# A change to a kernel

A Trainium2 kernel in raw Bass. Each change is traced through the code before it is run; then its result is given, and at the end why.

## The inputs

From the reference program:

~~~python
D_MODEL = 1024
BATCH = 1
SEQ = 256
DEPTH = 1
N_MIXERS = 2
MLSTM_HEADS = 4
MLSTM_DK = 128
MLSTM_DV = D_MODEL // MLSTM_HEADS
MLSTM_CHUNK = 128
QK_WIDTH = MLSTM_HEADS * MLSTM_DK
V_WIDTH = MLSTM_HEADS * MLSTM_DV
N_GATE_COLS = 4 * MLSTM_HEADS
MLSTM_IN_WIDTH = 2 * QK_WIDTH + 2 * V_WIDTH + N_GATE_COLS
FORGET_BIAS = 3.0
POOL_WINDOWS = (2, 4, 8, 16)
POOL_GROUPS = len(POOL_WINDOWS)
POOL_GROUP_WIDTH = D_MODEL // POOL_GROUPS
D_FF = 4 * D_MODEL
PLE_DIM = 256
N_MLSTM_LAYERS = (DEPTH + N_MIXERS - 1) // N_MIXERS
N_POOL_LAYERS = DEPTH // N_MIXERS
EPS = 1e-6
CHUNK = 64
Q_BLOCK = 128
FOX_HEADS = 8
FOX_HEAD_DIM = 64
FOX_WIDTH = FOX_HEADS * FOX_HEAD_DIM
RWKV_HEADS = 8
RWKV_HEAD_DIM = 64
RWKV_WIDTH = RWKV_HEADS * RWKV_HEAD_DIM
W_LORA = 64
A_LORA = 64
G_LORA = 128
GN_EPS = 64e-5
PEER_HEADS = 8
PEER_N_KEYS = 128
PEER_N_EXPERTS = PEER_N_KEYS * PEER_N_KEYS
PEER_HALF = 128
PEER_TOPK = 16
PEER_TOKEN_BLOCK = 128
DN_ALPHA = (2 * DEPTH) ** 0.25
LN_EPS = 1e-5
def setup_inputs(seed=0):
    out = dict(first_inputs(seed))
    for name, value in second_inputs(seed + 1).items():
        if name != "x":
            out[name + "_2"] = value
    return out
def setup_inputs(seed=0):
    import zlib
    import numpy as np
    out = dict(_drawn_inputs(seed))
    spreads = {}
    factors = {'norm_ple': 5.877,
     'ple_gate_b': 26.945,
     'fox_f_bias_2': 38.144,
     'rwkv_w2_2': 8.0,
     'rwkv_k_k_2': 37.732,
     'rwkv_k_a_2': 3.901,
     'rwkv_ln_g_2': 4.872,
     'rwkv_ln_b_2': 33.527,
     'ln1_b_2': 3.963,
     'ln2_b_2': 5.682}
    for name, (base, spread) in spreads.items():
        noise = np.random.default_rng([zlib.crc32(name.encode()), seed]).standard_normal(out[name].shape)
        drawn = base * np.exp(spread * noise) if base else spread * noise
        out[name] = __import__('jax').numpy.asarray(drawn.astype(out[name].dtype))
    for name, factor in factors.items():
        out[name] = (out[name] * factor).astype(out[name].dtype)
    return out
~~~

## The kernel

This version passes the check below. Parts that the changes do not touch are left out, as marked.

~~~python
from contextlib import ExitStack
import concourse.bass as bass
from concourse import mybir
ALU = mybir.AluOpType
ACT = mybir.ActivationFunctionType
F32 = mybir.dt.float32
F32R = mybir.dt.float32r
BF16 = mybir.dt.bfloat16
U32 = mybir.dt.uint32
AX_X = mybir.AxisListType.X
P = 128
S = 256
NT = S // P
D = 1024
KC = D // P
# ... lines 16 to 19 left out
MH, MDK, MDV = 4, 128, 256
FH, FD = 8, 64
RH, RN = 8, 64
CH_T = 64
NCH = S // CH_T
NPAIR = RH // 2
# ... lines 26 to 37 left out
FIRST = {}
_at = 0
for _name, _n in COUNTS:
    FIRST[_name] = _at
# ... lines 42 to 48 left out
    VEC[_name] = _at
    _at += _n
# ... lines 51 to 57 stand in the diff
    ("P0", "I", "T0", False, -1),
    ("T0", "P0", "P1", False, 0), ("P0", "T0", "T1", False, 0),
# ... lines 60 to 69 left out
def bass_blocks(nc, weights, x_in, p_in, vec_in, rows_in, gate_w_in, lora_in, mb_in, fb_in, out, rest_dram, x2_dram):
    with ExitStack() as ctx:
        base = 16512
        slab = ctx.enter_context(nc.sbuf_tensor("slab", [P, 53208], F32))
        def at(name, shape, dt, offset):
            return nc.alloc_sbuf_tensor_at(name, shape, dt, offset=base + offset)
        H = at("H", [P, NT, D], F32, 0)
        XH = at("XH", [P, KC, S], F32R, 8192)
        XL = at("XL", [P, KC, S], F32R, 16384)
# ... lines 79 to 93 left out
        A0 = 81664
        M0 = A0 + 114688
        mask_m = at("mask_m", [P, 2, 2, S], F32, M0)
        fpt = at("fpt", [P, 2, 384], F32, M0)
        mask_f = at("mask_f", [P, S], F32, M0 + 4096)
        mask_r = at("mask_r", [P, P], F32, M0 + 5120)
        blk_ones = at("blk_ones", [P, P], F32, M0 + 5632)
        blk16 = at("blk16", [P, 64], F32, M0 + 6144)
        resets = at("resets", [P, D], BF16, M0 + 6400)
        sel4 = at("sel4", [MH, MH, P], F32, M0 + 8448)
        sel8 = at("sel8", [FH, FH, P], F32, M0 + 10496)
        eye = at("eye", [P, CH_T], F32, M0 + 14592)
        neg_diag = at("neg_diag", [P, CH_T], F32, M0 + 14848)
        neg_off = at("neg_off", [P, CH_T], F32, M0 + 15104)
        head_of = at("head_of", [P, NPAIR, RH], F32, M0 + 15360)
        XS = at("XS", [P, NT, D], F32, A0)
        LNS = at("LNS", [P, NT, D], F32, A0 + 8192)
        qkT = at("qkT", [P, 2 * MH, S], F32, A0 + 8192)
        v1 = at("v1", [P, NT, MH, MDV + 1], F32, A0 + 16384)
        og = at("og", [P, NT, D], F32, A0 + 24640)
        hacc = at("hacc", [P, NT, D], F32, A0 + 32832)
# ... lines 115 to 120 stand in the diff
        GWH = at("GWH", [P, KC, 24], F32R, A0 + 62208)
# ... lines 122 to 130 left out
        SGP = at("SGP", [P, NT, D], F32, A0 + 88064)
# ... lines 132 to 140 left out
        fqk = at("fqk", [P, 8, S], F32, A0)
# ... lines 142 to 147 stand in the diff
        PK = at("PK", [P, NCH, 2, NPAIR, P], F32, A0 + 57344)
        BKT = at("BKT", [P, NCH, NPAIR, P], F32, A0 + 73728)
        UV = at("UV", [P, NCH, NPAIR, P], F32, A0 + 81920)
# ... lines 151 to 159 left out
        rn8 = at("rn8", [RH, S], F32, A0 + 69632)
        T = [at(f"T{k}", [P, 4, S], F32, A0 + 57344 + 4096 * k) for k in range(8)]
        GG = at("GG", [P, 4, S], F32, A0 + 104448)
        BON = at("BON", [P, 4, S], F32, A0 + 108544)
# ... lines 164 to 172 left out
        S2 = at("S2", [P, NPAIR, P], F32, A0 + 47104)
# ... lines 174 to 203 left out
        PS = ctx.enter_context(nc.psum_tensor("PS", [P, 8, 512], F32))
        iota_ps = PS[:, 3, S:S + P]
        sems = {}
        def sem(name):
            if name not in sems:
                sems[name] = ctx.enter_context(nc.semaphore(name))
            return sems[name]
# ... lines 211 to 218 left out
            return x.rearrange("p c (n t) -> p (c n) t", t=CH_T)
# ... lines 220 to 226 stand in the diff
        @block.sync
# ... lines 228 to 245 left out
        def _(pool):
            made = sem("pool_made")
            count = [0]
            def link(ins):
                count[0] += 1
                ins.then_inc(made, 1)
                pool.wait_ge(made, count[0])
            def keep(view, pattern, base, cm, op, fill=0.0):
                link(nc.gpsimd.affine_select(out=view, in_=view, compare_op=op, fill=fill, base=base,
                                             pattern=pattern, channel_multiplier=cm))
            link(nc.gpsimd.memset(ident[:, :], 1.0))
            keep(ident[:, :], [[-1, P]], 0, 1, ALU.is_equal)
            nc.gpsimd.memset(ones_row[:, :], 1.0).then_inc(sem("ident_ready"), 1)
            link(nc.gpsimd.memset(sel4[:, :, :], 1.0))
            keep(sel4[:, :, :], [[-1, MH], [0, P]], 0, 1, ALU.is_equal)
            link(nc.gpsimd.memset(sel8[:, :, :], 1.0))
            keep(sel8[:, :, :], [[-1, FH], [0, P]], 0, 1, ALU.is_equal)
            link(nc.gpsimd.memset(mask_m[:, :, :, :], 1.0))
            for sb in range(NT):
                keep(mask_m[:, 0, sb, :], [[1, S]], -sb * P, -1, ALU.is_ge)
# ... lines 266 to 290 left out
            def split_low(n, slot):
                pool.wait_ge(w_hi, n + 1)
                nc.gpsimd.tensor_tensor(WL[:, slot, :], RAW[:, slot, :], plain(WH[:, slot, :]),
                                        ALU.subtract).then_inc(w_lo, 1)
# ... lines 295 to 301 left out
        def _(act):
# ... lines 303 to 311 left out
            def feed(last):
                while feed_at[0] <= min(last + RING - 1, N_ITEMS - 1):
                    n = feed_at[0]
                    split_high(n, n % RING, n + 1 - RING if n >= RING else None)
                    feed_at[0] += 1
# ... lines 317 to 326 left out
            def root(src, dst, msem):
                act.wait_ge(sem("ms_ready"), msem)
                A(dst, src, ACT.Sqrt).then_inc(sem("sq_ready"), 1)
# ... lines 330 to 337 left out
            def evac_high(r, gain, chunks=range(KC)):
                for c in chunks:
                    act.wait_ge(sem("tr_ready"), 4 * r + c // 2 + 1)
                    src = PS[:, 4 + c // 2, (c % 2) * S:(c % 2 + 1) * S]
                    A(XH[:, c, :], src, ACT.Copy, scale=col(gain, c) if gain else 1.0).then_inc(sem("xh_ready"), 1)
# ... lines 343 to 359 left out
            act.wait_ge(sem("m_ready"), 1)
# ... lines 361 to 447 left out
            for m in range(RW_CHUNKS):
# ... lines 449 to 463 left out
                if m == 6:
                    for c in range(4):
# ... lines 466 to 481 stand in the diff
            for h2 in range(2):
                rows = slice(64 * h2, 64 * h2 + 64)
                last = nc.scalar.copy(part(VZ[rows], 1 - h2), chunked(SH[rows, V_AT:V_AT + 4, :]))
            last.then_inc(sem("vz_ready"), 1)
            def by_token(n):
                act.wait_ge(sem("tok_mm"), n + 1)
                dst = UV[:, n] if n < NCH else BKT[:, n - NCH]
                nc.scalar.copy(dst.rearrange("p q n -> p (q n)"), PS[:, 7, :]).then_inc(sem("tok_ready"), 1)
# ... lines 490 to 502 stand in the diff
                    last.then_inc(sem("lnb_ready"), 1)
# ... lines 504 to 509 stand in the diff
            act.wait_ge(sem("f_act"), 1)
            A(fr[:, 1, :], fr[:, 1, :], ACT.Exp, scale=-1.0).then_inc(sem("f_act"), 1)
            act.wait_ge(sem("f_act"), 2)
            A(fr[:, 1, :], fr[:, 1, :], ACT.Ln, bias=eps_c[0:FH, 0:1]).then_inc(sem("f_act"), 1)
            feed(FIRST["fox_v"] + 3)
            def gate_out(g):
                used(FIRST["gates"] + 4 * g + 3)
                for t in range(NT):
                    last = A(SG[:, t, g * 512:(g + 1) * 512], PS[:, GATE_BANK[g] + t, :], ACT.Sigmoid)
                last.then_inc(sem("gate_out"), 1)
            def f_exp(h):
# ... lines 521 to 525 left out
                A(PS[:, b, P:384], fp[:, h % 2, P:384], ACT.Exp, bias=ST[:, s0 + 3:s0 + 4], scale=FD ** -0.5,
                  accum_out=ST[:, s0 + 5:s0 + 6]).then_inc(sem("fexp_ready"), 1)
            def f_pt(h):
                act.wait_ge(sem("fpt_mm"), h + 1)
                if h >= 2:
# ... lines 531 to 539 stand in the diff
                    continue
                for half in range(2):
                    act.wait_ge(sem(f"inv_mm{half}"), k + 1)
# ... lines 543 to 558 stand in the diff
                                   PS[:, 1, 0:S].rearrange("p (q t) -> p q t", q=NPAIR)).then_inc(sem("yt_ready"), 1)
                f_pt(h)
                if h % 2 == 0:
                    act.wait_ge(sem("u_mm"), c + 1)
                    for h2 in range(2):
                        rows = slice(64 * h2, 64 * h2 + 64)
                        last = nc.scalar.copy(UV[rows, c, :, rows],
                                              PS[rows, h2, S:2 * S].rearrange("p (q n) -> p q n", n=RN))
# ... lines 567 to 576 stand in the diff
            feed(FIRST["p_fox"] + 1)
            for b in range(2):
# ... lines 579 to 700 left out
        def _(pe):
            mm = nc.tensor.matmul
            tp = nc.tensor.transpose
            def transposes(r, src, name, value, scale=None, chunks=range(KC)):
                pe.wait_ge(sem(name), value)
                for c in chunks:
                    for t in range(NT):
                        dst = PS[:, 4 + c // 2, (c % 2) * S + t * P:(c % 2) * S + (t + 1) * P]
                        part = src[:, t, c * P:(c + 1) * P]
                        if scale is None:
                            last = tp(dst, part, ident[:, :])
                        else:
                            last = mm(dst, part, scale[:, t, :], start=True, stop=True)
                    if c % 2:
                        last.then_inc(sem("tr_ready"), 1)
            def activations(r):
                return lambda k: wait("xl_ready", KC * r + k + 1)
# ... lines 718 to 721 left out
            def form_a(first, groups, per_group, xh, xl, bank=lambda g: 2 * (g % 2), free=None, seed=None, ready=None):
                n = first
                for g in range(groups):
                    if free:
                        free(g)
                    if seed:
                        seed(g)
                    for i in range(per_group):
                        if ready and g == 0:
                            ready(i)
                        pe.wait_ge(w_lo, n + 1)
                        for kk in range(2):
                            k = 2 * i + kk
                            wh = WH[:, n % RING, kk * 512:(kk + 1) * 512]
                            wl = WL[:, n % RING, kk * 512:(kk + 1) * 512]
                            for t in range(NT):
                                h, l = xh[:, k, t * P:(t + 1) * P], xl[:, k, t * P:(t + 1) * P]
                                last = split([(h, wh), (h, wl), (l, wh)], PS[:, bank(g) + t, :],
                                             k == 0 and not seed, k == 2 * per_group - 1)
                        last.then_inc(w_used, 1)
                        n += 1
# ... lines 743 to 754 left out
            def wait(name, value):
                if value > 0:
                    pe.wait_ge(sem(name), value)
# ... lines 758 to 776 left out
            form_a(FIRST["v"], 2, 4, XH, XL, bank=lambda g: 2 * g, free=lambda g: wait("gr_ready", 1) if g == 0 else None)
# ... lines 778 to 791 left out
            wait("m_ready", 1)
# ... lines 793 to 802 left out
            def scores(h):
                wait("sm_ready", 2 * h - 2)
                for sb in range(NT):
                    last = mm(PS[:, 4 + h % 2, sb * S:(sb + 1) * S], qkT[:, MH + h, sb * P:(sb + 1) * P],
                              qkT[:, h, :], start=True, stop=True)
                last.then_inc(sem("st_mm"), 1)
# ... lines 809 to 817 stand in the diff
                wait("p_ready", e + 1)
# ... lines 819 to 844 left out
            form_a(FIRST["mix_out"], 2, 4, XH, XL, bank=lambda g: 2 - 2 * g,
                   free=lambda g: wait("fin_done", 8) if g else wait("o_out", 3), ready=mixed_ready)
            transposes(T_MLP, H, "xs_ready", 5, DG)
            form_b(FIRST["w1"], 32, lambda m: PS[:, 4 + m % 4, 0:S], lambda m: wait("relu_ready", m - 3),
                   ready=activations(T_MLP))
            form_a(FIRST["w2"], 2, 16, ZH, ZL, ready=lambda i: wait("zl_ready", 2 * i + 2))
# ... lines 851 to 862 left out
            form_a(FIRST["ple_gate"], 2, 4, XH, XL, seed=bias,
                   ready=lambda i: activations(T_PLE)(2 * i + 1))
            form_a(FIRST["ple"], 2, 1, PTH, PTL, free=lambda g: wait("sgp_out", g + 1))
# ... lines 866 to 882 left out
            def key_sums():
                wait("kksq_ready", 4)
                for c in range(NPAIR):
                    last = mm(PS[0:RH, 7, 0:S], head_of[:, c, :], kk2[:, c, :], start=(c == 0), stop=(c == NPAIR - 1))
                last.then_inc(sem("norm_mm"), 1)
            def key_norms(half):
                wait("rn_ready", 1)
                wait("nk_ready", half)
                for c in range(2):
                    q = 2 * half + c
                    for h2 in range(2):
                        last = mm(PS[64 * h2:64 * h2 + 64, 7, c * S:(c + 1) * S], sel8[:, 2 * q + h2, 0:64], rn8[:, :],
                                  start=True, stop=True)
                last.then_inc(sem("norm_mm"), 1)
            for i in range(RW_CHUNKS):
# ... lines 898 to 908 stand in the diff
                src, c = (VZ, n) if n < NCH else (BK, n - NCH)
                for q in range(NPAIR):
                    last = tp(PS[:, 7, q * P:(q + 1) * P], src[:, q, c, :, :].rearrange("p a t -> p (a t)"), ident[:, :])
                last.then_inc(sem("tok_mm"), 1)
            def r_scores(n):
                wait("pk_ready", n)
                b = 64 * (n % 2)
                for q in range(NPAIR):
                    last = mm(PS[:, 3, q * P:(q + 1) * P], BK[b:b + 64, q, n // 2, :, :].rearrange("p a t -> p (a t)"),
# ... lines 918 to 940 stand in the diff
            form_a(FIRST["fox_v"], 1, 4, XH, XL, bank=lambda g: 4)
            def gate_part(j):
                g, n, k = j // 8, FIRST["gates"] + j // 2, j % 8
                bank = GATE_BANK[g]
                if k == 0:
                    wait(*[("fr_ready", 1), ("fv_ready", 1), ("gate_out", 1), ("gate_out", 3)][g])
                if k % 2 == 0:
                    pe.wait_ge(w_lo, n + 1)
                at_ = (k % 2) * 512
                wh, wl = WH[:, n % RING, at_:at_ + 512], WL[:, n % RING, at_:at_ + 512]
                for t in range(NT):
                    h, l = XH[:, k, t * P:(t + 1) * P], XL[:, k, t * P:(t + 1) * P]
                    last = split([(h, wh), (h, wl), (l, wh)], PS[:, bank + t, :], k == 0, k == 7)
                if k % 2:
                    last.then_inc(w_used, 1)
            def f_scores(h):
                b = 64 * (h % 2)
                wait("fnorm_ready", h)
                for t in range(NT):
# ... lines 960 to 967 stand in the diff
                wait("fpt_ready", h)
# ... lines 969 to 983 left out
            def inverse_step(k, half):
# ... lines 985 to 992 left out
                for u in range(UNITS):
                    unit = UNITS * half + u
                    for h2 in range(2):
                        rows = slice(64 * h2, 64 * h2 + 64)
                        right = eye[rows, :] if b == "I" else inv[b][rows, unit, :]
                        last = mm(PS[rows, 2 * half + h2, u * CH_T:(u + 1) * CH_T], inv[a][rows, unit, :], right,
# ... lines 999 to 1011 stand in the diff
                for q in range(NPAIR):
                    for h2 in range(2):
                        rows = slice(64 * h2, 64 * h2 + 64)
                        dst = PS[rows, 0, q * 64:(q + 1) * 64]
                        if c:
                            mm(dst, CR[:, q, c, 0, :], S2[:, q, rows], start=True, stop=True)
                        last = mm(dst, PK[:, c, h2, q, 0:64], UV[:, c, q, rows], start=(c == 0), stop=True,
                                  skip_group_check=True)
# ... lines 1020 to 1029 left out
            def state_out(c):
                wait("u_ready", c + 1)
                if c < NCH - 1:
# ... lines 1033 to 1041 stand in the diff
                                  start=(c == 0), stop=True, skip_group_check=True)
                last.then_inc(sem("y_mm"), 1)
            for half in range(2):
                wait(f"inv_added{half}", evacuated(len(INVERSE) - 1, True))
            for h in range(FH):
                if h % 2 == 0:
# ... lines 1048 to 1062 stand in the diff
                pe.wait_ge(w_lo, n + 1)
                for kk in range(2):
# ... lines 1065 to 1072 left out
            for b in range(2):
                mm(PS[:, b, :], blk_ones[:, :], YT[:, 2 * b:2 * b + 2, :], start=True, stop=True).then_inc(
# ... lines 1075 to 1077 left out
            for b in range(2):
                wait("ysq_ready", b + 1)
                mm(PS[:, 2 + b, :], blk_ones[:, :], T[0][:, 2 * b:2 * b + 2, :], start=True, stop=True).then_inc(
                    sem("gn_mm"), 1)
            fox_item(1)
            wait("gate_out", 4)
# ... lines 1084 to 1091 stand in the diff
            wait("ql_ready", LISTS)
            for i in range(2):
# ... lines 1094 to 1161 left out
        def _(dve):
# ... lines 1163 to 1165 left out
            def link(ins):
                steps[0] += 1
                ins.then_inc(step, 1)
                dve.wait_ge(step, steps[0])
            def wait(name, value):
                if value > 0:
                    dve.wait_ge(sem(name), value)
            def used(n):
                dve.wait_ge(w_used, n + 1)
            def mean_eps(dst, src, scale, eps):
                V.tensor_scalar(dst, src, scale, eps, ALU.mult, ALU.add).then_inc(sem("ms_ready"), 1)
            def root_mean(r):
# ... lines 1178 to 1181 left out
                V.scalar_tensor_tensor(rs, ST[:, 8 + 2 * r:10 + 2 * r], 1.0 / D, rs, ALU.mult, ALU.add).then_inc(
# ... lines 1183 to 1185 left out
            def normed(r):
# ... lines 1187 to 1190 left out
                last.then_inc(sem("xs_ready"), 1)
            def low_half(r, gain, chunks=range(KC)):
                for c in chunks:
                    wait("xh_ready", 8 * r + c // 2 * 2 + 2)
                    V.scalar_tensor_tensor(XL[:, c, :], PS[:, 4 + c // 2, (c % 2) * S:(c % 2 + 1) * S],
                                           col(gain, c) if gain else 1.0, plain(XH[:, c, :]), ALU.mult,
                                           ALU.subtract).then_inc(sem("xl_ready"), 1)
# ... lines 1198 to 1202 left out
            V.tensor_tensor(GWL[:, :, :], gw[:, :, :], plain(GWH[:, :, :]), ALU.subtract).then_inc(sem("gwl_ready"), 1)
# ... lines 1204 to 1211 left out
            for h2 in range(2):
                rows = slice(64 * h2, 64 * h2 + 64)
                ins = V.tensor_copy(eye[rows, :], ident[rows, rows])
# ... lines 1215 to 1230 left out
            for d in range(2):
                f, i_ = GR[:, 2 * d + 1, :], GR[:, 2 * d, :]
                link(V.scalar_tensor_tensor(GA[:, 0, :], f, 0.0, GA[:, 2 + d, :], ALU.min, ALU.subtract))
                order = slice(None) if d == 0 else slice(None, None, -1)
                link(V.tensor_tensor_scan(GA[:, 2 + d, order], GA[:, 0, order], GA[:, 0, order], 0.0, ALU.add,
                                          ALU.bypass))
# ... lines 1237 to 1243 stand in the diff
                used(FIRST["v"] + 4 * g + 3)
# ... lines 1245 to 1263 left out
            def finish(e):
# ... lines 1265 to 1270 left out
                for t in range(NT):
                    ins = V.tensor_scalar(den[t], raw[t], -1.0, least[t], ALU.mult, ALU.max)
                link(ins)
                for t in range(NT):
                    ins = V.scalar_tensor_tensor(den[t], raw[t], least[t], den[t], ALU.max, ALU.max)
# ... lines 1276 to 1291 left out
            def gated_heads(heads, part):
# ... lines 1293 to 1300 left out
                last.then_inc(sem("xs_ready"), 1)
# ... lines 1302 to 1333 left out
            def z_low(m):
                wait("zh_ready", m + 1)
                V.tensor_tensor(ZL[:, m, :], ZF[:, m % 4, :], plain(ZH[:, m, :]), ALU.subtract).then_inc(
# ... lines 1337 to 1349 left out
            V.tensor_tensor(PTL[:, :, :], PS[:, 0, :].rearrange("p (c s) -> p c s", c=2), plain(PTH[:, :, :]),
                            ALU.subtract).then_inc(sem("ptl_ready"), 1)
            wait("sgp_out", 2)
            for g in range(2):
                used(FIRST["ple"] + g)
                k = slice(g * 512, (g + 1) * 512)
                for t in range(NT):
                    ins = V.tensor_tensor(XS[:, t, k], PS[:, 2 * g + t, :], SGP[:, t, k], ALU.mult)
# ... lines 1358 to 1372 left out
            flat = lambda x: x.rearrange("p c s -> p (c s)")
            def shift(m):
                wait("z_ready", m + 1)
                V.scalar_tensor_tensor(SH[:, m, :], PS[:, 4 + m % 3, 0:S], ST[:, 48 + m:49 + m], Z[:, m % 4, 0:S],
                                       ALU.mult, ALU.add).then_inc(sem("sh_ready"), 1)
# ... lines 1378 to 1389 left out
            for m in range(6):
                shift(m)
            shift(6)
# ... lines 1393 to 1413 stand in the diff
            wait("keys_ready", 2)
            shift(11)
            write_keys(BB, 0)
            shift(12)
# ... lines 1418 to 1424 left out
            V.tensor_tensor(part(CR, 1), chunked(SH[:, R_AT:R_AT + 4, :]), chunked(decays), ALU.mult).then_inc(
# ... lines 1426 to 1440 left out
            def inverse_inputs(half):
                wait("inv_parts", 8 * half + 8)
                units = slice(UNITS * half, UNITS * half + UNITS)
                V.tensor_tensor(MINV[:, units, :], inv["P0"][:, units, :],
                                eye[:, :].unsqueeze(1).broadcast_to([P, UNITS, CH_T]), ALU.add).then_inc(sem("inv_in"), 1)
# ... lines 1446 to 1460 left out
            V.tensor_scalar(fr[:, 0, :], PS[0:FH, 7, 0:S], fbias[:, 0:1], None, ALU.add).then_inc(sem("fr_ready"), 1)
# ... lines 1462 to 1468 stand in the diff
            last.then_inc(sem("fv_ready"), 1)
            def f_max(h):
# ... lines 1471 to 1479 left out
                V.tensor_scalar(ST[:, s0 + 2:s0 + 4], ST[:, s0:s0 + 2], -float(FD) ** -0.5, None, ALU.mult).then_inc(
# ... lines 1481 to 1507 left out
            def yf_low(half):
                wait("yfh_ready", half + 1)
                V.tensor_tensor(flat(YFL[:, 2 * half:2 * half + 2, :]), PS[:, 5, :],
                                flat(plain(YFH[:, 2 * half:2 * half + 2, :])), ALU.subtract).then_inc(sem("yfl_ready"), 1)
# ... lines 1512 to 1522 left out
            for h in range(FH):
                c = h // 2
                if h % 2 == 0:
                    wait("z_mm", c + 1)
                    V.tensor_scalar(ZS[:, :, :].rearrange("p q n -> p (q n)"), PS[:, 0, 0:S], -1.0, None,
# ... lines 1528 to 1538 stand in the diff
                V.scalar_tensor_tensor(two(YC, b), PS[:, b, :], -1.0 / RN, two(YT, b), ALU.mult,
                                       ALU.add).then_inc(sem("yc_ready"), 1)
            yf_low(1)
# ... lines 1542 to 1544 left out
            for b in range(2):
# ... lines 1546 to 1548 left out
                for c in (2 * b, 2 * b + 1):
                    piece = PS[:, 2 + b, (c % 2) * S:(c % 2 + 1) * S]
                    ins = V.scalar_tensor_tensor(piece, piece, col("ln_g", c), BON[:, c, :], ALU.mult, ALU.add)
                link(ins)
                V.tensor_tensor(rstd, rstd, two(GG, b), ALU.mult).then_inc(sem("yr_ready"), 1)
            for b in range(2):
                wait("yrh_ready", b + 1)
                V.tensor_tensor(two(YRL, b), PS[:, 2 + b, :], two(plain(YRH), b), ALU.subtract).then_inc(
                    sem("yrl_ready"), 1)
            for g in range(2):
                used(FIRST["p_fox"] + 2 * g + 1)
                k = slice(g * 512, (g + 1) * 512)
                for t in range(NT):
                    last = V.tensor_tensor(XS[:, t, k], PS[:, 4 + 2 * g + t, :], SG[:, t, k], ALU.mult)
                last.then_inc(sem("pf_out"), 1)
            wait("pf_out", 2)
            for g in range(2):
# ... lines 1566 to 1577 stand in the diff
                s, m, r = ST[:, 80:84], ST[:, 88 + 2 * k:90 + 2 * k], ST[:, 96 + 2 * k:98 + 2 * k]
                wait("h_sum", 2 * k + 2)
                link(V.tensor_tensor(m, s[:, 0:2], s[:, 2:4], ALU.add))
# ... lines 1581 to 1583 left out
                for t in range(NT):
                    ins = V.scalar_tensor_tensor(XS[:, t, :], H[:, t, :], m[:, t:t + 1], gain[:, :], ALU.add, ALU.mult)
# ... lines 1586 to 1590 left out
                for t in range(NT):
                    V.scalar_tensor_tensor(H[:, t, :], XS[:, t, :], r[:, t:t + 1], shift[:, :], ALU.mult,
                                           ALU.add).then_inc(sem(ready), 1)
            layer_norm(0, LG1, LB1, "ln1_landed", "x2_ready")
            low_half(T_X2, None)
            for m in range(LISTS):
                wait("qh_ready", m + 1)
                V.tensor_tensor(QL[:, m, :], PS[:, 4 + m % 4, 0:S], plain(QH[:, m, :]), ALU.subtract).then_inc(
                    sem("ql_ready"), 1)
            wait("u_bank_free", NT)
            for t in range(NT):
                def best(values, top, index, lists, n):
                    for r in range(2):
                        for l in range(lists):
                            ins = V.max(top(l)[:, 8 * r:8 * r + 8], values(l))
                        link(ins)
                        for l in range(lists):
                            ins = V.max_index(index(l)[:, 8 * r:8 * r + 8], top(l)[:, 8 * r:8 * r + 8], values(l))
                        link(ins)
                        if r == 0:
                            for l in range(lists):
                                ins = V.match_replace(values(l), top(l)[:, 0:8], values(l), -3.0e38)
# ... lines 1613 to 1719 left out
def kernel(**inputs):
# ... lines 1721 to 1724 left out
    def form_a(w):
        k, n = w.shape
        return w.reshape(k // 256, 2, P, n // 512, 512).transpose(3, 0, 2, 1, 4).reshape(-1, P, D)
# ... lines 1728 to 1781 left out
~~~

## The check

Each version is built for the chip and then run in the instruction-level simulator with its race detector on. The run must end, and the outputs must be finite and agree with the reference within bounds. A version can fail by a data race, a semaphore race, a deadlock, NaN or inf, wrong values, a read of memory that it has not written, or a refusal by the build. The simulator fills memory that was never written with NaN and refuses most reads of bytes that still belong to an earlier tile.

## Change 1, to the kernel above

~~~diff
--- before.py
+++ after.py
@@ -51,7 +51,9 @@
 N_VEC = _at
 T_MIX, T_HEADS, T_MLP, T_PLE, T_X1, T_MERGED, T_X2 = range(7)
 GATE_BANK = [6, 4, 6, 6]
-GATE0_AT, F0_AT = 8, 10
+GATE_PARTS = [2] * 8 + [1] * 6 + [0]
+GATE_OUT_AT = {3: 0, 8: 1, 14: 2}
+F0_AT = 9
 RW_ORDER = [12, 13, 4, 5, 6, 7, 0, 1, 2, 3, 8, 9, 10, 11]
 LORA_AT, K_AT, R_AT, V_AT = 0, 2, 6, 10
 INVERSE = [
@@ -115,6 +117,8 @@
         WE = at("WE", [P, 2, 2, S], F32, A0 + 41024)
         SM = at("SM", [P, 2, 2, S], F32, A0 + 45120)
         GR = at("GR", [MH, 4, S], F32, A0 + 49216)
+        GRS = at("GRS", [MH, 4, S], F32R, A0 + 49216)
+        sel4r = at("sel4r", [MH, MH, P], F32R, M0 + 8448)
         GA = at("GA", [MH, 8, S], F32, A0 + 53312)
         AT = at("AT", [P, 8, MH], F32, A0 + 61504)
         grow = at("grow", [16, S], F32, A0 + 64512)
@@ -142,6 +146,8 @@
         fv = at("fv", [P, NT, 512], F32, A0 + 32768)
         fp = at("fp", [P, 2, 384], F32, A0 + 36864)
         fr = at("fr", [FH, 3, S], F32, C0 + 4160)
+        frs = at("frs", [FH, 2, 384], F32R, M0 + 6400)
+        sel8r = at("sel8r", [FH, FH, P], F32R, M0 + 10496)
         lora = at("lora", [P, 2, 512], F32, A0 + 24576)
         BK = at("BK", [P, NPAIR, NCH, 2, CH_T], F32, A0 + 40960)
         CR = at("CR", [P, NPAIR, NCH, 2, CH_T], F32, A0 + 49152)
@@ -220,7 +226,7 @@
         def part(x, k):
             return x[:, :, :, k, :].rearrange("p q c t -> p (q c) t")
         def score_bank(h):
-            return 6 if h == 0 else 3
+            return 5 if h == 0 else 3
         def plain(ap):
             return ap.bitcast(F32)
         block = ctx.enter_context(nc.Block())
@@ -466,16 +472,17 @@
                         last = A(four(2)[:, c, :], four(2)[:, c, :], ACT.Sigmoid, bias=col("a0", c))
                     last.then_inc(sem("sig_ready"), 1)
                 if m == 7:
-                    root(rn8[:, :], rn8[:, :], 8)
                     act.wait_ge(sem("sig_ready"), 2)
                     for c in range(4):
                         last = A(UU[:, c, :], four(2)[:, c, :], ACT.Identity, scale=col("k_a", c),
                                  bias=ST[:, 100 + c:101 + c])
                     last.then_inc(sem("scaled_ready"), 1)
                 if m == 8:
+                    root(rn8[:, :], rn8[:, :], 8)
+                if m == 9:
                     act.wait_ge(sem("cum_ready"), 1)
                     A(four(0), cum[:, :, :], ACT.Exp, scale=DECAY).then_inc(sem("growth_ready"), 1)
-                if m == 11:
+                if m == 12:
                     act.wait_ge(sem("keys_ready"), 2)
                     A(four(2), cum[:, :, :], ACT.Exp, scale=-DECAY).then_inc(sem("growth_ready"), 1)
             act.wait_ge(sem("sh_ready"), RW_CHUNKS)
@@ -490,13 +497,14 @@
             for m in range(8):
                 used(FIRST["fox_qk"] + m)
                 nc.scalar.copy(fqk[:, m, :], PS[:, 4 + (RW_CHUNKS + m) % 3, 0:S]).then_inc(sem("fqk_out"), 1)
-                by_token(m)
-                if m == 1:
+                if m:
+                    by_token(m - 1)
+                if m == 2:
                     act.wait_ge(sem("bk_ready"), 1)
                     for c in range(4):
                         last = A(four(0)[:, c, :], SH[:, R_AT + c, :], ACT.Copy, scale=col("r_k", c))
                     last.then_inc(sem("scaled_ready"), 1)
-                if m == 6:
+                if m == 7:
                     act.wait_ge(sem("bon_ready"), 1)
                     for c in range(4):
                         last = A(BON[:, c, :], BON[:, c, :], ACT.Identity, bias=col("ln_b", c))
@@ -504,6 +512,7 @@
             act.wait_ge(sem("lora_mm"), 2)
             nc.scalar.copy(GG[:, :, :].rearrange("p c s -> p (c s)"), PS[:, 0:2, :].rearrange("p b n -> p (b n)")).then_inc(
                 sem("gg_ready"), 1)
+            by_token(7)
             feed(FIRST["fox_v"])
             act.wait_ge(sem("fr_ready"), 1)
             A(fr[:, 1, :], fr[:, 0, :], ACT.Abs).then_inc(sem("f_act"), 1)
@@ -531,9 +540,9 @@
                     act.wait_ge(sem("fo_mm"), h - 1)
                 nc.scalar.copy(fpt[:, h % 2, :], PS[:, 4, 0:384]).then_inc(sem("fpt_ready"), 1)
             for k, (_, _, dst, adds, _) in enumerate(INVERSE):
-                feed(FIRST["gates"] + (k + 1) // 2)
-                if k == GATE0_AT:
-                    gate_out(0)
+                feed(FIRST["gates"] + (2 + sum(GATE_PARTS[:k])) // 2)
+                if k in GATE_OUT_AT:
+                    gate_out(GATE_OUT_AT[k])
                 if k == F0_AT + 1:
                     f_exp(0)
                 if adds:
@@ -543,16 +552,15 @@
                     units = slice(UNITS * half, UNITS * half + UNITS)
                     nc.scalar.copy(inv[dst][0:64, units, :].rearrange("p u n -> p (u n)"),
                                    PS[0:64, 2 * half, :]).then_inc(sem(f"inv_low{half}"), 1)
-            gate_out(1)
             def yf_high(half):
                 act.wait_ge(sem("fo_mm"), 4 * half + 4)
                 nc.scalar.copy(YFH[:, 2 * half:2 * half + 2, :].rearrange("p c s -> p (c s)"), PS[:, 5, :]).then_inc(
                     sem("yfh_ready"), 1)
             for h in range(FH):
                 c = h // 2
-                feed(FIRST["gates"] + 8 + h)
+                feed(FIRST["gates"] + 12 + h // 2)
                 if h == 4:
-                    gate_out(2)
+                    yf_high(0)
                 if h % 2:
                     act.wait_ge(sem("y_mm"), c + 1)
                     nc.scalar.copy(YT[:, :, c * CH_T:(c + 1) * CH_T],
@@ -567,10 +575,8 @@
                     last.then_inc(sem("u_ready"), 1)
                 if h + 1 < FH:
                     f_exp(h + 1)
-                if h == 4:
-                    yf_high(0)
+            yf_high(1)
             gate_out(3)
-            yf_high(1)
             for b in range(2):
                 act.wait_ge(sem("yc_ready"), b + 1)
                 A(T[0][:, 2 * b:2 * b + 2, :], YC[:, 2 * b:2 * b + 2, :], ACT.Square).then_inc(sem("ysq_ready"), 1)
@@ -809,9 +815,9 @@
                 if h == 1:
                     wait("at_ready_m", 1)
                 wait("w_ready", 2 * h - 2)
-                for d in range(2):
-                    last = mm(PS[:, 6 + h % 2, d * S:(d + 1) * S], sel4[:, h, :], GA[:, 6 + d, :], start=True,
-                              stop=True)
+                for part_ in range(2):
+                    last = mm(PS[:, 6 + h % 2, :], sel4r[:, h, :], GRS[:, 2 * part_:2 * part_ + 2, :], start=part_ == 0,
+                              stop=part_ == 1)
                 last.then_inc(sem("mb_mm"), 1)
             def numerators(e):
                 h, d = e // 2, e % 2
@@ -898,11 +904,11 @@
                 second_item(i, ready=activations(T_X1) if i == 0 else None)
                 if i == 4:
                     decay_and_rate()
-                if i == 6:
+                if i == 7:
                     key_sums()
-                if i == 8:
+                if i == 9:
                     key_norms(0)
-                if i == 9:
+                if i == 10:
                     key_norms(1)
             def by_token(n):
                 wait("tok_ready", n)
@@ -918,23 +924,26 @@
                               CR[b:b + 64, q, n // 2, :, :].rearrange("p a t -> p (a t)"), start=True, stop=True)
                 last.then_inc(sem("sc_mm"), 1)
             for m in range(8):
-                if m == 5:
+                if m == 6:
                     wait("bonp_ready", 1)
                     for b in range(2):
                         last = mm(PS[:, b, :], blk_ones[:, :], BP[:, 2 * b:2 * b + 2, :], start=True, stop=True)
                     last.then_inc(sem("bon_mm"), 1)
                 second_item(RW_CHUNKS + m)
-                if m == 0:
+                if m == 1:
                     wait("vz_ready", 1)
                     wait("z_zero", 2)
                     wait("nk_ready", 2)
                     wait("bk_ready", 1)
-                by_token(m)
-                r_scores(m)
+                if m:
+                    by_token(m - 1)
+                    r_scores(m - 1)
             wait("bon_ready", 1)
             for c in range(4):
                 last = mm(four(0)[:, c, :], lora[:, 1, c * P:(c + 1) * P], LT[:, 1, :], start=True, stop=True)
             last.then_inc(sem("lora_mm"), 1)
+            by_token(7)
+            r_scores(7)
             wait("tok_ready", 2 * NCH)
             small_gates(PS[0:FH, 7, 0:S], FWH, FWL).then_inc(sem("f_mm"), 1)
             wait("fqk_out", 8)
@@ -960,8 +969,10 @@
                     n = (t + 1) * P
                     dst = PS[:, score_bank(h), t * P:t * P + n]
                     mm(dst, fqk[b:b + 64, h // 2, t * P:(t + 1) * P], fqk[b:b + 64, 4 + h // 2, 0:n], start=True,
-                       stop=False)
-                    last = mm(dst, sel8[:, h, :], fr[:, 2, 0:n], start=False, stop=True)
+                       stop=False, skip_group_check=True)
+                for part_ in range(2):
+                    last = mm(PS[:, score_bank(h), 0:384], sel8r[:, h, :], frs[:, part_, :], start=False,
+                              stop=part_ == 1, skip_group_check=True)
                 last.then_inc(sem("fs_mm"), 1)
             def f_transposes(h):
                 wait("fnorm_ready", h + 1)
@@ -999,13 +1010,15 @@
                                   start=True, stop=True)
                 last.then_inc(sem(f"inv_mm{half}"), 1)
             gate_part(0)
+            gate_part(1)
             for k in range(len(INVERSE)):
                 for half in range(2):
                     inverse_step(k, half)
-                gate_part(k + 1)
+                for j in range(GATE_PARTS[k]):
+                    gate_part(2 + sum(GATE_PARTS[:k]) + j)
                 if k == F0_AT:
                     wait("nc8_ready", 1)
-                    wait("gate_out", 1)
+                    wait("gate_out", 2)
                     f_scores(0)
             def state_in(c):
                 wait("s_ready", c)
@@ -1033,9 +1046,10 @@
                     for q in range(NPAIR):
                         last = mm(PS[:, 2, q * P:(q + 1) * P], BKT[:, c, q, :], UV[:, c, q, :], start=True, stop=True)
                     last.then_inc(sem("su_mm"), 1)
+                if c:
+                    for q in range(NPAIR):
+                        mm(PS[:, 1, q * 64:(q + 1) * 64], S2[:, q, :], CR[:, q, c, 1, :], start=True, stop=True)
                 for q in range(NPAIR):
-                    if c:
-                        mm(PS[:, 1, q * 64:(q + 1) * 64], S2[:, q, :], CR[:, q, c, 1, :], start=True, stop=True)
                     for h2 in range(2):
                         rows = slice(64 * h2, 64 * h2 + 64)
                         last = mm(PS[rows, 1, q * 64:(q + 1) * 64], UV[:, c, q, rows], PK[:, c, h2, q, 64:128],
@@ -1048,15 +1062,12 @@
                     state_in(h // 2)
                 else:
                     state_out(h // 2)
-                if h == 0:
-                    wait("gate_out", 2)
                 f_transposes(h)
                 if h + 1 < FH:
                     f_scores(h + 1)
                 if h % 2 == 0:
                     solve(h // 2)
-                gate_part(16 + 2 * h)
-                gate_part(17 + 2 * h)
+                gate_part(24 + h)
                 f_values(h)
             def fox_item(c):
                 n = FIRST["p_fox"] + c
@@ -1084,8 +1095,11 @@
             fox_item(2)
             fox_item(3)
             form_a(FIRST["p_rwkv"], 2, 2, YRH, YRL, ready=lambda i: wait("yrl_ready", i + 1))
-            transposes(T_MERGED, XS, "xs_ready", 7)
-            form_a(FIRST["w_o"], 2, 4, XH, XL, ready=lambda i: activations(T_MERGED)(2 * i + 1))
+            def merged_half(i):
+                if i % 2 == 0:
+                    transposes(T_MERGED, XS, "xs_ready", 7 + i // 2, chunks=range(2 * i, 2 * i + 4))
+                activations(T_MERGED)(2 * i + 1)
+            form_a(FIRST["w_o"], 2, 4, XH, XL, ready=merged_half)
             transposes(T_X2, H, "x2_ready", 2)
             form_b(FIRST["peer_q"], LISTS, lambda m: PS[:, 4 + m % 4, 0:S], lambda m: wait("ql_ready", m - 3),
                    ready=activations(T_X2))
@@ -1237,7 +1251,10 @@
                 link(V.tensor_tensor(GA[:, 4 + d, :], i_, GA[:, 2 + d, :], ALU.subtract))
                 link(V.tensor_tensor_scan(GA[:, 6 + d, order], GA[:, 4 + d, order], GA[:, 4 + d, order], 0.0, ALU.max,
                                           ALU.bypass))
-            V.tensor_tensor(GA[:, 0:2, :], GA[:, 2:4, :], GA[:, 6:8, :], ALU.add).then_inc(sem("m_ready"), 1)
+            V.tensor_tensor(GA[:, 0:2, :], GA[:, 2:4, :], GA[:, 6:8, :], ALU.add)
+            link(V.tensor_copy(GRS[:, 0:2, :], GA[:, 6:8, :]))
+            V.tensor_tensor(GRS[:, 2:4, :], GA[:, 6:8, :], plain(GRS[:, 0:2, :]), ALU.subtract).then_inc(
+                sem("m_ready"), 1)
             for m in range(4, 8):
                 qk_copy(m)
             for g in range(2):
@@ -1393,21 +1410,21 @@
             wait("sig_ready", 1)
             V.tensor_tensor_scan(flat(cum[:, :, :]), resets[:, :], PS[:, 0:2, :].rearrange("p b n -> p (b n)"), 0.0,
                                  ALU.mult, ALU.add).then_inc(sem("cum_ready"), 1)
+            shift(7)
             wait("norm_mm", 1)
             V.tensor_scalar(rn8[:, :], PS[0:RH, 7, 0:S], 1e-24, None, ALU.max).then_inc(sem("ms_ready"), 1)
-            shift(7)
+            shift(8)
             wait("sq_ready", 8)
             V.reciprocal(rn8[:, :], rn8[:, :]).then_inc(sem("rn_ready"), 1)
-            shift(8)
             wait("scaled_ready", 1)
             V.tensor_tensor(KM[:, :, :], UU[:, :, :], SH[:, K_AT:K_AT + 4, :], ALU.mult).then_inc(sem("keys_ready"), 1)
+            shift(9)
             key_directions(0)
-            shift(9)
             wait("growth_ready", 1)
             wait("keys_ready", 1)
             write_keys(KM, 1)
+            shift(10)
             key_directions(1)
-            shift(10)
             wait("sig_ready", 2)
             wait("nk_ready", 2)
             V.tensor_tensor(BB[:, :, :], NKK[:, :, :], four(2), ALU.mult).then_inc(sem("keys_ready"), 1)
@@ -1462,7 +1479,12 @@
             wait("f_act", 3)
             link(V.scalar_tensor_tensor(fr[:, 0, :], fr[:, 0, :], 0.0, fr[:, 1, :], ALU.min, ALU.subtract))
             link(V.tensor_tensor_scan(fr[:, 1, :], fr[:, 0, :], fr[:, 0, :], 0.0, ALU.add, ALU.bypass))
-            V.tensor_scalar(fr[:, 2, :], fr[:, 1, :], -float(FD) ** 0.5, None, ALU.mult).then_inc(sem("nc8_ready"), 1)
+            link(V.tensor_scalar(fr[:, 2, :], fr[:, 1, :], -float(FD) ** 0.5, None, ALU.mult))
+            V.tensor_copy(frs[:, 0, 0:P], fr[:, 2, 0:P])
+            link(V.tensor_copy(frs[:, 0, P:384], fr[:, 2, :]))
+            V.tensor_tensor(frs[:, 1, 0:P], fr[:, 2, 0:P], plain(frs[:, 0, 0:P]), ALU.subtract)
+            V.tensor_tensor(frs[:, 1, P:384], fr[:, 2, :], plain(frs[:, 0, P:384]), ALU.subtract).then_inc(
+                sem("nc8_ready"), 1)
             used(FIRST["fox_v"] + 3)
             for t in range(NT):
                 last = V.tensor_copy(fv[:, t, :], PS[:, 4 + t, :])
@@ -1528,11 +1550,11 @@
                                     ALU.mult).then_inc(sem("zs_ready"), 1)
                 elif c < NCH - 1:
                     next_state(c)
+                if h == 4:
+                    yf_low(0)
                 if h + 1 < FH:
                     f_max(h + 1)
                     f_norm(h + 1)
-                if h == 4:
-                    yf_low(0)
             two = lambda x, b: flat(x[:, 2 * b:2 * b + 2, :])
             for b in range(2):
                 wait("gn_mm", b + 1)
@@ -1566,12 +1588,12 @@
                 used(FIRST["p_rwkv"] + 2 * g + 1)
                 k = slice(g * 512, (g + 1) * 512)
                 for t in range(NT):
-                    ins = V.tensor_tensor(flat(T[3 - 2 * g][:, 2 * t:2 * t + 2, :]), PS[:, 2 * g + t, :],
+                    ins = V.tensor_tensor(PS[:, 2 * g + t, :], PS[:, 2 * g + t, :],
                                           SG[:, t, D + g * 512:D + (g + 1) * 512], ALU.mult)
                 link(ins)
                 for t in range(NT):
-                    last = V.tensor_tensor(XS[:, t, k], XS[:, t, k], flat(T[3 - 2 * g][:, 2 * t:2 * t + 2, :]), ALU.add)
-            last.then_inc(sem("xs_ready"), 1)
+                    last = V.tensor_tensor(XS[:, t, k], XS[:, t, k], PS[:, 2 * g + t, :], ALU.add)
+                last.then_inc(sem("xs_ready"), 1)
             low_half(T_MERGED, None)
             add_to_h(FIRST["w_o"], 4, DN_ALPHA)
             def layer_norm(k, gain, shift, landed, ready):
~~~

### Trace

**1. Hunks in order.**
- Constants: `GATE_PARTS`, `GATE_OUT_AT`, `F0_AT = 9`.
- New float32r views: `GRS` over `GR`, `sel4r` over `sel4`, `sel8r` over `sel8`; `frs` is placed at M0+6400.
- `score_bank(0)` goes from 6 to 5.
- Scalar queue: `root(rn8)`, growth exps, `by_token`, `gate_out`, `yf_high` and feeds move.
- PE: the bias matmul of the first mixer uses `GRS`; `key_sums`, `key_norms`, `by_token` and `r_scores` move one item later; `f_scores` adds its bias over columns 0:384; gate parts are redistributed; `state_out` hoists the `S2` products; `merged_half` splits the transposes.
- Vector: `GRS` and `frs` splits, shift order, `yf_low`, merge product in PSUM, `xs_ready` per half.

**2. `GRS`.** It holds 4·256·4 = 4096 bytes at A0+49216, ending at 53312 where `GA` starts. Could it overwrite gates still in use? Both `i_` and `f` are read by earlier Vector instructions of the d loop, followed by links. The low half reads `plain(GRS[:, 0:2, :])` after `link(V.tensor_copy(GRS[:, 0:2, :], ...))`. `m_ready` rises on the last instruction, behind the `GA[:, 0:2]` add on the same strict FIFO. The two matmuls cover all 512 columns of one bank, start on part 0 and stop on part 1, so they form one group with one region. `sel4r` reads ones and zeros already written at the same bytes. This closes.

**3. `frs`.** 2·384·4 = 3072 bytes, M0+6400 to M0+9472, over `resets` (to 8448) and the first 1024 bytes of `sel4`. `resets` is read by the cumulative scan, earlier on Vector. `sel4r` is read in the first mixer, whose results precede everything here. Columns 0:128 hold `fr` 0:128 and columns 128:384 hold `fr` 0:256, which matches the two score blocks. The layout closes.

**4. Gate schedule.** The parts sum to 16+6 = 22; with the initial two, 24, then h = 0..7 gives 24..31, so 32 in all.
- Group 0 ends with j=7 at k=2; `gate_out(0)` is at k=3.
- Group 1 is j=8..15 at k=3..6, and `gate_out(1)` is at k=8.
- Group 2 is j=16..23 at k=7..13, and `gate_out(2)` is at k=14. Its bank wait, `gate_out` 1, is met from k=3.
- Group 3 waits `gate_out` 3 at h=0, which the scalar queue gives at k=14.

Feeds: at k=0 the last item is gates+1, so gates+0 must be used, and parts 0 and 1 have done it. At k=14 the item is gates+12, needing gates+11, finished by j=23 at k=13. At h=2 it is gates+13, needing gates+12, finished by j=25 at h=1. No cycle.

**5. Bank 5 for `f_scores(0)`.** At k=9 PE waits `gate_out` 2, after group 1 was read from banks 4 and 5. `f_exp(0)` follows at k=10. `f_values(0)` comes after `f_transposes(0)`, which waits `fnorm_ready` 1. The bank's ownership closes, and bank 4 is free for the transposes through the same wait.

**6. Written bits in `f_scores`.** The first two matmuls for a head are:
- t=0: `dst` columns 0:128, start=True, stop=False.
- t=1: `dst` columns 128:384, start=True, stop=False.

Then `mm(PS[:, score_bank(h), 0:384], sel8r[:, h, :], frs[:, part_, :], start=False, ...)` runs twice. Does the t=0 product survive? The Trainium skill's PSUM page states that a starting matmul clears the bits of the whole 2 KiB bank over the quadrants it writes, keeping data, and that a later matmul without start overwrites where the bit is clear. The output is 128 partitions, so all quadrants are covered. After t=1, bits 128:384 are set and bits 0:128 are clear. Part 0 therefore adds on 128:384 but overwrites 0:128 with the high half of the bias; part 1 adds the low half. The query-key product of the first 128 tokens is lost for every head. Before the change each bias matmul came straight after its own start, so no second start lay between. `skip_group_check=True` concerns a check only; no printed line sets the bits again.

**7. Written bits in `state_out`.** For c=1..3 the new loop issues `mm(PS[:, 1, q * 64:(q + 1) * 64], S2[:, q, :], CR[:, q, c, 1, :], start=True, stop=True)` for q=0,1,2,3. After q=3 only columns 192:256 have bits set. The following products use start=(c == 0), which is False. For q=0, h2=0, rows 0:64 of columns 0:64 have clear bits, so the `S2` term is overwritten; h2=1 does the same on rows 64:128. The same holds for q=1 and q=2; only q=3 adds. For c=0 nothing is hoisted and the result is right. The carried state is thus dropped from three of four head pairs in three of four chunks. `state_in` keeps start and add adjacent for each `dst` and stays right.

**8. Second mixer order.** Vector: shift(7), then `norm_mm` 1 from PE item 7, shift(8), then `sq_ready` 8 from `root` at m=8, then `rn_ready`. PE waits for `rn_ready` at item 9; item 9 needs bank 4, freed by shift(6). shift(9) precedes `growth_ready` 1 from m=9. `key_directions(1)` follows shift(10), and PE item 10 needs shift(7). At m=12 `keys_ready` 2 arrives before shift(11), and item 12 needs only shift(9). No cycle in the printed part.

**9. Token transposes.** PE `by_token(7)` waits `tok_ready` 7, given by scalar `by_token(6)` at m=7. Scalar `by_token(7)` stands after the `GG` copy, and `lora_mm` 2 is issued by PE before its own `by_token(7)`. The Vector lines giving `bon_ready` are left out, so their position relative to `r_scores(7)` is not decided here.

**10. `yf_high(0)` at h=4.** It waits `fo_mm` 4, from `f_values(3)`. `yf_low(0)` at h=4 follows through `yfh_ready` 1. `yf_high(1)` waits `fo_mm` 8, and nothing PE needs for it stands behind it. Closed.

**11. Merge.** `V.tensor_tensor(PS[...], PS[...], SG...)` has one PSUM input and an fp32 output; the add has `XS` and one PSUM input. Both are legal. `xs_ready` reaches 7 after g=0 and 8 after g=1. `merged_half(0)` waits 7 and transposes chunks 0..3, i.e. columns 0:512; i=2 waits 8 for chunks 4..7. `w_o` writes banks 0,1 after 7 and banks 2,3 after 8, when Vector has read them. Closed.

**12. Weighing.** The run should reach its end with finite numbers, since step 6 drops a finite term and step 7 drops another. Both losses happen on every schedule. Step 6 is met first and removes the attention logits for a whole key block of every head. Step 7 damages the recurrent branch. Neither is a rounding effect. The remaining doubt is whether the simulator clears bits bank-wide as the chip does; if it does, the outputs differ from the reference.

Verdict before the run: it gives wrong values (chance of passing: 30 in 100).

### Result

The version read memory that it had not written, or went out of bounds.

~~~text
RuntimeError: Attempt to read data for sbuf tensor sel4r_89 (id: 47) accessed memory that's potentially conflicting with
  - sel4_73 (line 77, 
~~~

## Trying a fix

The message names a read through `sel4r_89` (id 47) whose bytes conflict with `sel4_73`; line 77 is printed beside `sel4_73`, and the rest is cut. `sel4r` and `sel4` both lie at M0+8448. Pool fills them only through `sel4`: a memset, then `keep`. The change adds `sel4r` and reads it in the first bias matmul, yet nothing writes through it, which step 2 took as enough. `sel8r` at M0+10496 repeats the slip in `f_scores`. The repair must hand both ranges over by a write: a Pool copy after each `keep`, rounded to float32r like other such operands. `key_norms` then has to read `plain(sel8r)`. The copies add no increment, so `made` keeps its counts. Steps 6 and 7 hold as later faults: bias opens the score bank, and each `S2` product returns beside its additions.

~~~diff
--- before.py
+++ after.py
@@ -265,6 +265,8 @@
             link(nc.gpsimd.memset(sel4[:, :, :], 1.0))
             keep(sel4[:, :, :], [[-1, MH], [0, P]], 0, 1, ALU.is_equal)
+            nc.gpsimd.tensor_copy(sel4r[:, :, :], sel4[:, :, :])
             link(nc.gpsimd.memset(sel8[:, :, :], 1.0))
             keep(sel8[:, :, :], [[-1, FH], [0, P]], 0, 1, ALU.is_equal)
+            nc.gpsimd.tensor_copy(sel8r[:, :, :], sel8[:, :, :])
             link(nc.gpsimd.memset(mask_m[:, :, :, :], 1.0))
             for sb in range(NT):
@@ -898,5 +900,5 @@
                     q = 2 * half + c
                     for h2 in range(2):
-                        last = mm(PS[64 * h2:64 * h2 + 64, 7, c * S:(c + 1) * S], sel8[:, 2 * q + h2, 0:64], rn8[:, :],
+                        last = mm(PS[64 * h2:64 * h2 + 64, 7, c * S:(c + 1) * S], plain(sel8r[:, 2 * q + h2, 0:64]), rn8[:, :],
                                   start=True, stop=True)
                 last.then_inc(sem("norm_mm"), 1)
@@ -966,12 +968,12 @@
                 b = 64 * (h % 2)
                 wait("fnorm_ready", h)
+                for part_ in range(2):
+                    mm(PS[:, score_bank(h), 0:384], sel8r[:, h, :], frs[:, part_, :], start=part_ == 0,
+                       stop=False, skip_group_check=True)
                 for t in range(NT):
                     n = (t + 1) * P
                     dst = PS[:, score_bank(h), t * P:t * P + n]
-                    mm(dst, fqk[b:b + 64, h // 2, t * P:(t + 1) * P], fqk[b:b + 64, 4 + h // 2, 0:n], start=True,
-                       stop=False, skip_group_check=True)
-                for part_ in range(2):
-                    last = mm(PS[:, score_bank(h), 0:384], sel8r[:, h, :], frs[:, part_, :], start=False,
-                              stop=part_ == 1, skip_group_check=True)
+                    last = mm(dst, fqk[b:b + 64, h // 2, t * P:(t + 1) * P], fqk[b:b + 64, 4 + h // 2, 0:n],
+                              start=False, stop=True, skip_group_check=True)
                 last.then_inc(sem("fs_mm"), 1)
             def f_transposes(h):
@@ -1047,8 +1049,7 @@
                         last = mm(PS[:, 2, q * P:(q + 1) * P], BKT[:, c, q, :], UV[:, c, q, :], start=True, stop=True)
                     last.then_inc(sem("su_mm"), 1)
-                if c:
-                    for q in range(NPAIR):
+                for q in range(NPAIR):
+                    if c:
                         mm(PS[:, 1, q * 64:(q + 1) * 64], S2[:, q, :], CR[:, q, c, 1, :], start=True, stop=True)
-                for q in range(NPAIR):
                     for h2 in range(2):
                         rows = slice(64 * h2, 64 * h2 + 64)
~~~

Each float32r table is now written through its own name before PE reads it, and the printed float32 reader follows. The bias pair covers columns 0:384 before either product adds, so no second start clears bits; `state_out` has its old order. The main risks are a left-out reader of `sel4` or `sel8`, a refusal of the unlinked same-bytes copies, and an unseen ordering fault in the moved items. Those leave the odds a little above even. Chance of passing: 57 in 100.

The patched version passed the check.

The check passed, so the refused read is gone and no further fault showed; the patched version was not run on a chip. For the refused read the patch only quiets the check: its two Pool copies, for `sel4r` and `sel8r`, write the same 1.0 and 0.0 over the same bytes. The PSUM hunks take away the two faults that would give wrong numbers. The wait that orders PE behind the unlinked copies stands in left-out lines, so for that order only the passing run speaks. The hoist in `state_out` is given up. The copies and the two PSUM hunks were tested only together. "must hand both ranges over by a write" is too strong: one tensor, written and read by both dtypes, would also meet the ownership rule.

## Why change 1 failed

The deciding rule is the check's own: most reads of bytes belonging to another tensor are refused, even at the same address. Before the change the reads of `sel4` and `sel8` used the tensors that Pool had filled. `GRS` and `frs` also lie over other tensors, but Vector writes them under their own names before the reads.

For this fault alone only the checker objects: the bytes hold the 1.0 and 0.0 that were written, at the address read. The PSUM faults of steps 6 and 7 would give wrong numbers on trn2 by the Trainium skill's PSUM page (not run). No run showed them, since the first one stopped earlier and the patch had mended them before the second.

The trace in hindsight. Step 2 went wrong: "`sel4r` reads ones and zeros already written at the same bytes. This closes." Matching addresses were taken as enough. Searching the printed code for a write named `sel4r` finds none, while `GRS` has its own `tensor_copy` and subtraction. Step 6 examined `sel8r` only for written bits. The failure comes in the first mixer, before the places ranked in step 12. Step 12's "The run should reach its end with finite numbers" and the verdict of wrong values were therefore false: the read was refused and the run stopped.

Steps 6 and 7 agree with the PSUM page on written bits, and the patched version has neither fault. In `f_scores` only the first bias matmul of a head starts, over columns 0:384, and the products add to it; in `state_out` each start again stands directly before the additions to its own columns. Step 12 overstates the first loss: the lost product is one block, columns 0:128 from t=0, while the t=1 product in 128:384 keeps its terms.

To carry over. When a change adds a second tensor at an existing address to read the bytes under another dtype, find a write under that new name before its first read; equal addresses do not satisfy this checker.
